# A change to a kernel

A Trainium2 kernel in raw Bass. Each change is traced through the code before it is run; then its result is given, and at the end why.

## The inputs

From the reference program:

~~~python
D_MODEL = 1024
BATCH = 1
SEQ = 512
DEPTH = 2
HEAD_DIM = 64
Q_BLOCK = 128
EPS = 1e-6
NEG_INF = -1e30
A_HEADS = 8
A_PATTERNS = ((128, 1), (512, 4), (2048, 16))
B_HEADS = 4
B_DK = 64
B_DV = 128
B_GATE_RANK = 16
B_GATE_TAU = 16.0
B_CHUNK = 64
C_HEADS = 8
C_KV_HEADS = 2
C_WINDOW = 128
D_HEADS = 8
D_Q_RANK = 384
D_KV_RANK = 256
D_NOPE = 64
D_ROPE = 32
D_V = 64
ROPE_BASE = 10000.0
D_FF = -(-8 * D_MODEL // (3 * 256)) * 256
L0_IN_SIZES = (A_HEADS * HEAD_DIM, A_HEADS * HEAD_DIM, A_HEADS * HEAD_DIM,
               B_HEADS * B_DK, B_HEADS * B_DK, B_HEADS * B_DV, B_HEADS * B_DV, B_GATE_RANK)
L0_IN = sum(L0_IN_SIZES)
L0_MIX = A_HEADS * HEAD_DIM + B_HEADS * B_DV
L1_IN_SIZES = (C_HEADS * HEAD_DIM, C_KV_HEADS * HEAD_DIM, C_KV_HEADS * HEAD_DIM,
               D_Q_RANK, D_KV_RANK, D_ROPE)
L1_IN = sum(L1_IN_SIZES)
L1_MIX = C_HEADS * HEAD_DIM + D_HEADS * D_V
N_EVEN = (DEPTH + 1) // 2
N_ODD = DEPTH // 2
GRID_W = 64
CTX_LEN = 256
N_MIXERS = 2
def setup_inputs(seed=0):
    out = dict(first_inputs(seed))
    for name, value in second_inputs(seed + 1).items():
        if name != "x":
            out[name + "_2"] = value
    return out
def setup_inputs(seed=0):
    import zlib
    import numpy as np
    out = dict(_drawn_inputs(seed))
    spreads = {}
    factors = {'norm_ffn_post': 3.097,
     'gla_norm': 3.304,
     'mla_q_norm': 8.0,
     'mla_kv_norm': 7.469,
     'ctx_2': 2.899,
     'c_ctx_2': 3.631,
     'norm1_g_2': 2.757,
     'norm2_g_2': 3.103,
     'ga_b_in_2': 8.0,
     'ga_ln_g_2': 8.0,
     'ga_ln_b_2': 8.0,
     'ga_b_s_2': 5.233,
     'ga_b_out_2': 8.0,
     'rw_w1_2': 8.0,
     'rw_w2_2': 8.0,
     'rw_a0_2': 3.274,
     'rw_a1_2': 6.447,
     'rw_a2_2': 6.36,
     'rw_k_k_2': 172.128,
     'rw_k_a_2': 2.945,
     'rw_ln_g_2': 6.78,
     'rw_ln_b_2': 62.059,
     'moe_b_grp_2': 8.0,
     'moe_b_exp_2': 8.0,
     'swa_sinks': 24.155}
    for name, (base, spread) in spreads.items():
        noise = np.random.default_rng([zlib.crc32(name.encode()), seed]).standard_normal(out[name].shape)
        drawn = base * np.exp(spread * noise) if base else spread * noise
        out[name] = jnp.asarray(drawn.astype(out[name].dtype))
    for name, factor in factors.items():
        out[name] = (out[name] * factor).astype(out[name].dtype)
    return out
~~~

## The kernel

This version passes the check below. Parts that the changes do not touch are left out, as marked.

~~~python
import math
from contextlib import ExitStack
import numpy as np
import concourse.bass as bass
from concourse import mybir
F32 = mybir.dt.float32
F32R = mybir.dt.float32r
I32 = mybir.dt.int32
ACT = mybir.ActivationFunctionType
ALU = mybir.AluOpType
AX = mybir.AxisListType
P = 128
D = 1024
SEQ = 512
CTX = 256
ALL = SEQ + CTX
KD = D // P
NT = SEQ // P
NA = ALL // P
BANK = 512
EPS = 1e-6
class Stage:
# ... lines 23 to 29 left out
    def sb(self, name, shape, dt=F32):
        return self.stack.enter_context(self.nc.sbuf_tensor(f"{self.name}_{name}", shape, dt))
    def ps(self, name, shape, dt=F32):
        return self.stack.enter_context(self.nc.psum_tensor(f"{self.name}_{name}", shape, dt))
    def sem(self, name):
        s = self.nc.alloc_semaphore(f"{self.name}_{name}")
        self.sems.append(s)
        return s
    def block(self):
        return self.nc.Block()
# ... lines 40 to 50 left out
    def __init__(self, eng, sem, base=0):
        self.eng, self.sem, self.base, self.n = eng, sem, base, 0
# ... lines 53 to 62 left out
def project(nc, name, hT, n_tok, jobs, const=None, parts=None, mix=None):
# ... lines 64 to 76 left out
        stored, mixed = st.sem("stored"), st.sem("mixed")
# ... lines 78 to 169 left out
            def _(act):
                ends("act", act, nc.scalar, Chain(act, act_step), act_done)
            @block.vector
            def _(dve):
                if mix:
                    h, xx, mu = mix
                    for k in range(len(ks)):
                        nc.vector.scalar_tensor_tensor(out=hT[:, k, :], in0=xx[:, k, :], scalar=mu[:, k:k + 1], in1=h[:, k, :],
                                                       op0=ALU.mult, op1=ALU.add).then_inc(mixed, 1)
                ends("dve", dve, nc.vector, Chain(dve, dve_step), dve_done)
def project_split(nc, name, hT, n_tok, jobs, const=None, parts=None, mix=None):
# ... lines 181 to 184 left out
        w_hi, w_lo = ([st.sb(f"w_{n}{u}", [P, BANK], F32R) for u in range(2)] for n in ("hi", "lo"))
        x_hi, x_lo = ([st.sb(f"x_{n}{u}", [P, hT.shape[2]], F32R) for u in range(2)] for n in ("hi", "lo"))
# ... lines 187 to 192 left out
        stored, mixed = st.sem("stored"), st.sem("mixed")
# ... lines 194 to 262 left out
            def _(pool):
                for t, (c, k) in enumerate(steps):
                    width = jobs[c]["w"].shape[1]
                    pool.wait_ge(w_hi_made, t + 1)
                    nc.gpsimd.tensor_tensor(w_lo[t % 2][:, 0:width], w[t % RAW][:, 0:width], w_hi[t % 2][:, 0:width], ALU.subtract).then_inc(w_lo_made, 1)
# ... lines 268 to 304 left out
def copy_to(dest, columns=None):
    def epi(which, engine, chain, j, n0, ps):
        ps = ps[:, 0:columns or ps.shape[1]]
        if which == "act":
            return engine.activation(dest(j, n0), ps, ACT.Copy)
        return engine.tensor_copy(dest(j, n0), ps)
    return epi
def norm_transpose(nc, name, S, tiles, hT, cols=None, rows=None, h_dram=None, scaled=True, lo=None):
    T = len(tiles)
# ... lines 314 to 413 left out
                def _(sp):
                    for t in range(T):
                        sp.wait_ge(xn_ready, t + 1)
                        sp.dma_start(h_dram[t * P:(t + 1) * P, :], xn[t % 2][:]).then_inc(stored[t % 2], 16)
                    for u in range(min(2, T)):
                        sp.wait_ge(stored[u], 16 * ((T - u + 1) // 2))
def residual_norm(nc, name, S, y, x_tiles, gain_row):
    T = len(x_tiles)
# ... lines 422 to 431 left out
            def _(sp):
                sp.dma_start(row[:], gain_row.partition_broadcast(P)).then_inc(row_loaded, 16)
            @block.scalar
            def _(act):
                steps = Chain(act, act_step)
                for t in range(T):
                    steps.step(nc.scalar.activation(junk[:], y[:, t, :], ACT.Square, accum_out=ss[:, t:t + 1]))
                steps.wait()
                nc.scalar.activation(rms[:], ss[:], ACT.Sqrt, scale=1.0 / D, bias=S.eps6[:, 0:1]).then_inc(rms_ready, 1)
# ... lines 441 to 462 left out
def attention(nc, name, S, qT, kT, v, out, heads, dh, scale, back, group=1, slope0=None, rel=None, extra=None,
              causal=None, sinks=None):
    W = 4 * P
# ... lines 466 to 472 left out
        bias = [st.sb(f"bias{u}", [P, W]) for u in range(2 if causal is None else 1)] * (1 if causal is None else 2)
# ... lines 474 to 630 left out
A_PATTERNS = ((128, 1), (512, 4), (2048, 16))
# ... lines 632 to 634 left out
    count = sum(((delta >= 0) & (delta <= w) & (delta % d == 0)).astype(np.int64) for w, d in A_PATTERNS)
# ... lines 636 to 645 left out
B_HEADS, B_DK, B_DV, B_CHUNK = 4, 64, 128, 64
# ... lines 647 to 654 left out
            def _(act):
                steps = Chain(act, act_step)
                steps.step(nc.scalar.activation(t1[:], zf, ACT.Abs))
                steps.step(nc.scalar.activation(t1[:], t1[:], ACT.Exp, scale=-1.0))
                steps.step(nc.scalar.activation(t1[:], t1[:], ACT.Ln, bias=S.ones[:, 0:1]))
            @block.vector
            def _(dve):
                steps = Chain(dve, dve_step)
                steps.step(nc.vector.tensor_scalar(t2[:], zf, 0.0, 1.0 / 16, ALU.min, ALU.mult))
                dve.wait_ge(act_step, 3)
                steps.step(nc.vector.scalar_tensor_tensor(out=t1[:], in0=t1[:], scalar=-1.0 / 16, in1=t2[:], op0=ALU.mult, op1=ALU.add))
            @block.sync
            def _(sp):
                sp.wait_ge(dve_step, 2)
                sp.dma_start(log_a.rearrange("(t p) c -> p t c", p=P), t1[:].rearrange("p (t c) -> p t c", t=NT)).then_inc(stored, 16)
                sp.wait_ge(stored, 16)
# ... lines 671 to 682 left out
        o, gate = st.sb("o", [P, NT, B_DV]), st.sb("gate", [P, NT, B_DV])
# ... lines 684 to 693 left out
        A, V = 12, 20
# ... lines 695 to 818 left out
def swiglu_up(nc, name, h_hi, h_lo, w_gate_up, guT, cond, ada_w, ada, spare):
    AC = ada_w.shape[1] // (FT + 2)
    assert AC * (FT + 2) == ada_w.shape[1]
    with Stage(nc, name) as st:
        w = st.sb("w", [P, 2, KD, P])
        w_hi, w_lo = ([st.sb(f"w_{n}{u}", [P, 2, KD, P], F32R) for u in range(2)] for n in ("hi", "lo"))
# ... lines 825 to 835 left out
        with st.block() as block:
# ... lines 837 to 871 left out
            def _(pool):
                with pool.Fori(0, FT // 2) as i:
                    for u in range(2):
                        for g in range(2):
                            pool.wait_ge(hi_made, 4 * i + 2 * u + g + 1)
                            nc.gpsimd.tensor_tensor(w_lo[u][:, g], w[:, g], w_hi[u][:, g], ALU.subtract).then_inc(lo_made, 1)
            @block.scalar
            def _(act):
# ... lines 880 to 884 left out
                def gate(s, u):
# ... lines 886 to 897 left out
            def _(dve):
                dve.sem_inc(multiplied, AHEAD)
                def ada_terms(c, u, k0):
                    dve.wait_ge(ada_loaded[u], 16 * k0 + 16)
                    for n in range(TERMS):
                        k, which = n // 2, n % 2
                        dst, src = ada[:, which, bass.ds(c * AC, AC)], ada_buf[u][:, k, :]
# ... lines 905 to 921 left out
D_HEADS, D_NOPE, D_ROPE = 8, 64, 32
# ... lines 923 to 929 left out
def mla_heads(nc, name, S, q, kv, k_rope, cos, sin, qT_d, kT_d, v_d):
    half = D_ROPE // 2
    HQ = D_NOPE + D_ROPE
    with Stage(nc, name) as st:
# ... lines 934 to 948 left out
        with st.block() as block:
            @block.sync
            def _(sp):
# ... lines 952 to 955 left out
                for g in range(G):
                    sp.wait_ge(emptied[g % 2], g // 2 + 1)
                    dst = qT_d if g < D_HEADS else kT_d
# ... lines 959 to 963 left out
            def _(pool):
                for t in range(NT):
                    nc.gpsimd.tensor_copy(kk[:, t, :, 0:D_NOPE], kv4[:, t, :, 0:D_NOPE]).then_inc(pool_step, 1)
# ... lines 967 to 1000 left out
            def _(act):
                for g in range(0, G, 2):
                    empty("act", nc.scalar, act, g)
# ... lines 1004 to 1019 left out
            def _(sp):
                for dst, src in pairs:
                    sp.dma_start(dst, src).then_inc(loaded, 16)
                sp.wait_ge(loaded, 16 * len(pairs))
def gated_ffn(nc, name, S, x_tiles, hT, gcol, post_row, w_gate_up, w_down, ada_w, modulate):
    with ExitStack() as mem:
        guT = mem.enter_context(nc.sbuf_tensor(name + "_guT", [P, FT, SEQ], F32))
        with ExitStack() as mem2:
            h_hi, h_lo = (mem2.enter_context(nc.sbuf_tensor(f"{name}_h_{n}", [P, KD, SEQ], F32R)) for n in ("hi", "lo"))
            norm_transpose(nc, name + "n", S, x_tiles, h_hi, cols=[(gcol, None)] * NT, lo=h_lo)
            ada = mem2.enter_context(nc.sbuf_tensor(name + "_ada", [P, 2, N_MOD * D], F32))
# ... lines 1031 to 1047 left out
def dram(nc, name, shape, dt=F32):
    return nc.dram_tensor(name, shape, dt, kind="Internal").ap()
FIRST_COLS = (("norm_mix_pre", 2 * KD), ("norm_ffn_pre", 2 * KD), ("mla_q_norm", 3), ("mla_kv_norm", 2))
def first_block(nc, S, a, x_tiles, hT, mods):
# ... lines 1052 to 1056 left out
    mixed = dram(nc, "mixed0", [SEQ, D])
    norm_transpose(nc, "n0", S, x_tiles, hT, cols=[(c["norm_mix_pre"][:, 0:KD], None)] * NT)
# ... lines 1059 to 1062 left out
    with ExitStack() as mem:
        def sb(n, shape):
            return mem.enter_context(nc.sbuf_tensor(n, shape, F32))
# ... lines 1066 to 1069 left out
        jobs = [dict(w=w[:, 512 * n:512 * n + 512], mode="F", epi=copy_to(lambda j, n0, n=n: qka[:, 4 * n + j, :]),
                     stores=[(qk_a[8 * n:8 * n + 8].rearrange(two, u=2), qka[:, 4 * n:4 * n + 4])]) for n in range(2)]
# ... lines 1072 to 1091 left out
    with ExitStack() as mem:
        def sb(n, shape):
            return mem.enter_context(nc.sbuf_tensor(n, shape, F32))
# ... lines 1095 to 1132 left out
E_GROUPS, E_PER, N_EXP, HID = 4, 8, 32, 512
def modulation(nc, name, S, ada, bias_cols, gcol, cols, mods):
    N = N_MOD * KD
    with Stage(nc, name) as st:
        sums = st.sb("sums", [P, 2, N])
        rows = [st.sb(f"rows{w}", [N, P]) for w in range(2)]
        p_sum = [st.ps(f"p_sum{w}", [P, N]) for w in range(2)]
        p_row = [st.ps(f"p_row{w}", [N, P]) for w in range(2)]
        summed, biased, turned, copied, dve_step, stored = (st.sem(n) for n in ("summed", "biased", "turned", "copied", "dve_step", "stored"))
# ... lines 1142 to 1163 left out
            def _(act):
                for w in range(2):
                    act.wait_ge(turned, w + 1)
                    nc.scalar.activation(rows[w][:], p_row[w][:], ACT.Copy).then_inc(copied, 1)
            @block.sync
            def _(sp):
                for w in range(2):
                    sp.wait_ge(copied, w + 1)
                    sp.dma_start(mods[w].rearrange("(k p) -> k p", p=P), rows[w][:]).then_inc(stored, 16)
                sp.wait_ge(stored, 32)
# ... lines 1174 to 1179 left out
            def _(sp):
                sp.dma_start(g[:], g_row.partition_broadcast(P)).then_inc(loaded, 16)
                for w in range(len(out)):
                    sp.dma_start(out[w][0], mods[w, 4 * D:5 * D].partition_broadcast(P)).then_inc(loaded, 16)
                    sp.dma_start(out[w][1], mods[w, 3 * D:4 * D].partition_broadcast(P)).then_inc(loaded, 16)
                sp.wait_ge(loaded, 16 * (1 + 2 * len(out)))
            @block.vector
            def _(dve):
                steps = Chain(dve, dve_step)
                dve.wait_ge(loaded, 16 * (1 + 2 * len(out)))
                for w in range(len(out)):
                    steps.mark(nc.vector.scalar_tensor_tensor(out=out[w][0], in0=out[w][0], scalar=1.0, in1=g[:], op0=ALU.add, op1=ALU.mult))
                steps.wait()
def gated_residual(x_tile, gate_row, tmp):
    def epi(which, engine, chain, j, n0, ps):
        chain.step(engine.tensor_tensor(tmp[:, j % 2], ps, gate_row(j), ALU.mult))
        return engine.tensor_tensor(x_tile(j), x_tile(j), tmp[:, j % 2], ALU.add)
    return epi
def spatial_gate(nc, name, S, uT, v, ln_cols, w_sT, b_s):
    gain, shift = ln_cols
    with Stage(nc, name) as st:
# ... lines 1201 to 1208 left out
        normed, mixed, emptied, gated = st.sem("normed"), st.sem("mixed"), st.sem("emptied"), st.sem("gated")
        dve_step, var_ready, rms_ready, scale_ready = st.sem("dve_step"), st.sem("var_ready"), st.sem("rms_ready"), st.sem("scale_ready")
        nb = W_GMLP // BANK
        with st.block() as block:
            @block.sync
            def _(sp):
                sp.dma_start(ws[:], w_sT).then_inc(ws_loaded, 16)
                sp.dma_start(offset[:], b_s.partition_broadcast(P)).then_inc(bs_loaded, 16)
            @block.vector
            def _(dve):
# ... lines 1219 to 1243 left out
                def gate(t):
# ... lines 1245 to 1261 left out
            def _(act):
                for t in range(NA):
                    act.wait_ge(var_ready, t + 1)
                    nc.scalar.activation(rms[:], mv[:, 1:2], ACT.Sqrt, bias=S.eps[:, 1:2]).then_inc(rms_ready, 1)
                    act.wait_ge(scale_ready, t + 1)
                    nc.scalar.activation(v[:, t, :], v[:, t, :], ACT.Identity, scale=rstd[:, t % 2:t % 2 + 1],
                                         bias=centre[:, t % 2:t % 2 + 1]).then_inc(normed, 1)
            @block.gpsimd
            def _(pool):
                for t in range(NA):
                    for q in range(4):
                        n = 4 * t + q
                        pool.wait_ge(emptied, n + 5)
                        u = uT[:, 4 * q:4 * q + 4, t * P:(t + 1) * P]
                        nc.gpsimd.tensor_tensor(u, u, gates[n % 4][:], ALU.mult).then_inc(gated, 1)
# ... lines 1277 to 1295 left out
RING = 6
def route(nc, name, S, logits, T, spill_pairs, a, dest, weight, table, experts, y):
    n_pairs = BASE_PAIRS + spill_pairs
    n_spill = 2 * spill_pairs
    M = 2 * T - 1
    with Stage(nc, name) as st:
        def sb(n, shape, dt=F32):
            return st.sb(n, shape, dt)
        rank4, rank8 = sb("rank4", [P, 4]), sb("rank8", [P, 8])
        before, column = sb("before", [P, P]), sb("column", [P, 1])
# ... lines 1306 to 1313 left out
        first = sb("first", [P, T])
# ... lines 1315 to 1317 left out
        steps_of, base, spill = sb("steps", [P, M]), sb("base", [P, N_EXP]), sb("spill", [P, N_EXP])
# ... lines 1319 to 1365 left out
            def _(act):
                act.wait_ge(shifted, 1)
                nc.scalar.activation(ge[:], gd[:], ACT.Exp).then_inc(exp_ready, 1)
                act.wait_ge(differed, 1)
                nc.scalar.activation(ediff[:], diff[:], ACT.Exp).then_inc(exp_ready, 1)
# ... lines 1371 to 1450 left out
            def _(sp):
                for s in range(RING):
                    for half in range(2):
                        sp.dma_start(ring[:, s, half], slot_source(s, half, w_gu, w_d)).then_inc(slot_loaded[s], 16)
def experts_run(nc, name, S, spill_pairs, table, experts, h, w_gu, w_d, y, ring, slot_loaded):
# ... lines 1456 to 1459 left out
    with Stage(nc, name) as st:
        erow = st.sb("experts", [1, n_spill + 1], I32)
        rows = st.sb("rows", [P, 1], I32)
        xg, xT = st.sb("xg", [P, D]), st.sb("xT", [P, KD, P])
        sg, act_in = st.sb("gate", [P, HID]), st.sb("gated", [P, HID])
# ... lines 1465 to 1480 left out
        with st.block() as block:
# ... lines 1482 to 1576 left out
            def _(act):
                spilled = spilled_pairs(act)
                act.sem_inc(y_copied[0], 1)
                def pair(i):
# ... lines 1581 to 1589 left out
                    nc.scalar.activation(yo[:, 0:BANK], p_y[0][:], ACT.Copy).then_inc(y_copied[0], 1)
# ... lines 1591 to 1596 left out
            def _(dve):
                spilled = spilled_pairs(dve)
                dve.sem_inc(gated, 1)
                dve.sem_inc(y_copied[1], 1)
                def pair(i):
# ... lines 1602 to 1608 left out
                    nc.vector.tensor_copy(yo[:, BANK:D], p_y[1][:]).then_inc(y_copied[1], 1)
# ... lines 1610 to 1616 left out
    T = len(tiles)
# ... lines 1618 to 1624 left out
            def _(sp):
                for w, (_, gate_row) in enumerate(streams):
                    sp.dma_start(row[w][:], gate_row.partition_broadcast(P)).then_inc(loaded, 16)
# ... lines 1628 to 1657 left out
def moe(nc, name, S, a, layer, streams, hT, mods):
    tiles = [(t, w) for ts, w in streams for t in ts]
    T = len(tiles)
# ... lines 1661 to 1668 left out
    with ExitStack() as mem:
        def sb(n, shape, dt=F32):
            return mem.enter_context(nc.sbuf_tensor(f"{name}_{n}", shape, dt))
        dest, weight = sb("dest", [P, 2, T], I32), sb("weight", [P, 2, T])
        with ExitStack() as mem1:
            ring = mem1.enter_context(nc.sbuf_tensor(f"{name}_ring", [P, RING, 2, 2, D], F32))
            first_weights(nc, name + "w", ring, slot_loaded, w_gu, w_d)
            with ExitStack() as mem2:
                rows = [[mem2.enter_context(nc.sbuf_tensor(f"{name}_row{w}{n}", [P, D], F32)) for n in range(2)] for w in range(len(streams))]
# ... lines 1678 to 1688 left out
        S.fetched = S.pool_sems[layer][3:5]
        combine(nc, name + "c", S, [(ts, mods[w, 5 * D:6 * D]) for ts, w in streams], dest, weight, y)
def gmlp(nc, S, a, x_tiles, c_tiles, hT, mods):
    with ExitStack() as mem:
        def sb(n, shape):
            return mem.enter_context(nc.sbuf_tensor("gm_" + n, shape, F32))
# ... lines 1695 to 1701 left out
                def epi(which, engine, chain, j, n0, ps):
                    f = 4 * c + j
                    return engine.activation(uT[:, f, n0:n0 + ps.shape[1]], ps, ACT.Gelu, bias=bias_u[:, f:f + 1])
                return epi
            def epi_v(c):
                def epi(which, engine, chain, j, n0, ps):
                    return engine.activation(v[:, j, c * BANK:(c + 1) * BANK], ps, ACT.Gelu)
# ... lines 1709 to 1716 left out
        W = BANK
# ... lines 1718 to 1727 left out
def second_block_a(nc, S, a, x_tiles, c_tiles, hT, mods):
    cols = S.mod_cols[0]
# ... lines 1730 to 1751 left out
HEADS, HK = 16, 64
# ... lines 1753 to 1755 left out
GRID = 64
LEVELS = 5
LOG_DECAY = -math.exp(-0.5)
def token_shift(nc, name, hT, xx):
    rows = SEQ // GRID
# ... lines 1761 to 1790 left out
def backward(x):
    return x.rearrange("p (c t) -> p c t", t=CH)[:, ::-1, :]
def chunked(x):
    return x.rearrange("p (c t) -> p c t", t=CH)
def rwkv_scan(nc, name, S, a, kF, rF, sgF, aF, vS, yS, bS):
# ... lines 1796 to 1807 left out
    with Stage(nc, name) as st:
        sb = st.sb
# ... lines 1810 to 1813 left out
        cols_all = sb("cols", [P, HEADS, 4])
# ... lines 1815 to 1827 left out
        T = sb("T", [P, STEPS, CH])
# ... lines 1829 to 1849 left out
        lo, hi = slice(0, HK), slice(HK, P)
# ... lines 1851 to 1865 left out
        def cols(h, c):
            return cols_all[:, h, c:c + 1]
        LAST = HEADS - 1
        with st.block() as block:
            @block.sync
            def _(sp):
                for dst, src in ((masks, a["rw_masks"]), (join, a["rw_join"]), (eye, a["rw_eye"]), (keep, a["rw_keep"]),
                                 (cols_all, a["rw_cols"].rearrange("h p c -> p h c"))):
                    sp.dma_start(dst[:], src).then_inc(s["const_loaded"], 16)
                def load(h):
                    hs = slice(h * HK, h * HK + HK)
                    for z, rows in ((0, lo), (1, hi)):
                        for dst, src in ((k2, kF), (r2, rF), (sg, sgF), (aa, aF)):
                            sp.dma_start(dst[rows, :], src[z][hs, :]).then_inc(s["loaded"], 16)
                def load_v(h):
                    for z, rows in ((0, lo), (1, hi)):
                        sp.dma_start(vs[h % 2][rows, :, :], vS[z].rearrange("s t c -> t s c")[:, :, h * HK:h * HK + HK]).then_inc(v_loaded[h % 2], 16)
                def store(d, src, h, sem):
                    for z, rows in ((0, lo), (1, hi)):
                        sp.dma_start(d[z].rearrange("(c t) n -> t c n", t=CH)[:, :, h * HK:h * HK + HK], src[rows, :, :]).then_inc(sem, 16)
# ... lines 1886 to 1942 left out
            def _(act):
                A = nc.scalar.activation
                def walk_x(w, j):
                    act.wait_ge(s["x_ready"], w * STEPS + j + 1)
                    A(X[:], x_psum, ACT.Copy).then_inc(s["x_copied"], 1)
                def walk_sa(w, j):
                    act.wait_ge(s["sa_ready"], w * STEPS + j + 1)
                    A(SA[:], sa_psum, ACT.Copy).then_inc(s["sa_copied"], 1)
                def exps(*of):
                    for dst, rows, src, sign in of:
                        A(dst[rows, :], src[rows, :], ACT.Exp, scale=sign).then_inc(s["exp_ready"], 1)
                def factor_part(h, slot):
                    if slot == 0:
                        act.wait_ge(s["loaded"], h * 16 * LOADS + 16 * LOADS)
                        A(lw[:], sg[:], ACT.Copy, scale=LOG_DECAY).then_inc(s["lw_ready"], 1)
                        A(sq[:], k2[:], ACT.Square, scale=cols(h, 0)).then_inc(s["sq_ready"], 1)
                    if slot == 2:
                        act.wait_ge(s["ss_ready"], h + 1)
                        A(nrm[:], ss_bank, ACT.Sqrt, bias=S.eps[:, 3:4]).then_inc(s["nrm_ready"], 1)
                    if slot == 5:
                        act.wait_ge(s["g_ready"], h + 1)
                        A(em[:], cs(L)[:, :, CH - 1], ACT.Exp, scale=0.5).then_inc(s["exp_ready"], 1)
# ... lines 1965 to 1970 left out
                def body(h, walk, ahead):
                    u = h % 2
                    for g in range(NG):
# ... lines 1974 to 1977 left out
                        for n, dst in enumerate((bT[u], kT[u])):
                            act.wait_ge(s["tr_ready"], h * 2 * NG + 2 * g + n + 1)
                            A(dst[:, g4, :], quad(tr_bank[n]), ACT.Copy).then_inc(s["tr_copied"], 1)
                        act.wait_ge(s["t0_ready"], h * NG + g + 1)
                        A(T[:, g4, :], quad(t0_bank), ACT.Copy).then_inc(s["t0_copied"], 1)
                    def copy_z(n):
# ... lines 1984 to 1986 left out
                        A(Z[n % 2][:], quad(z_bank[n % 2]), ACT.Copy).then_inc(s["z_copied"], 1)
# ... lines 1988 to 2004 left out
            def _(dve):
# ... lines 2006 to 2019 left out
                def factor_part(c, h, slot):
# ... lines 2021 to 2039 left out
                    if slot in (8, 9):
                        dve.wait_ge(s["rb_ready"], 2 * h + slot - 7)
                        part = slice((slot - 8) * H2, (slot - 7) * H2)
                        V.scalar_tensor_tensor(out=kk[:, part], in0=k2[:, part], scalar=cols(h, 0), in1=rb_bank, op0=ALU.mult, op1=ALU.mult).then_inc(s["kk_made"], 1)
# ... lines 2044 to 2062 left out
                def body(h, walk, ahead):
# ... lines 2064 to 2087 left out
                    V.tensor_tensor(yb[:], vs[u][:, CSTEPS:, :], bon[:].rearrange("p (c o) -> p c o", o=1).broadcast_to([P, lat, HK]), ALU.mult).then_inc(s["bonus_done"], 1)
# ... lines 2089 to 2259 left out
def rwkv_join(nc, name, S, a, yS, bS, gate, out):
    with Stage(nc, name) as st:
        y = [[st.sb(f"y{n}{u}", [P, D]) for n in range(4)] for u in range(2)]
        gain, shift = st.sb("gain", [P, D]), st.sb("shift", [P, D])
        g = [st.sb(f"gate{u}", [P, D]) for u in range(2)]
# ... lines 2265 to 2268 left out
        pool_step, summed, bonus_ready = st.sem("pool_step"), st.sem("summed"), st.sem("bonus_ready")
        def hv(x):
            return x[:].rearrange("p (h c) -> p h c", c=HK)
        def per_head(x):
            return x[:].rearrange("p (h o) -> p h o", o=1).broadcast_to([P, HEADS, HK])
        SV = 7
        with st.block() as block:
            @block.sync
            def _(sp):
                sp.dma_start(gain[:], a["rw_ln_g_2"].partition_broadcast(P)).then_inc(const_loaded, 16)
                sp.dma_start(shift[:], a["rw_ln_b_2"].partition_broadcast(P)).then_inc(const_loaded, 16)
                for t in range(NT):
                    if t >= 2:
                        sp.wait_ge(dve_step, SV * (t - 1))
                    rows = slice(t * P, (t + 1) * P)
                    for n, src in ((0, yS[0]), (2, bS[0])):
                        sp.dma_start(y[t % 2][n][:], src[rows, :]).then_inc(loaded[t % 2], 16)
# ... lines 2286 to 2289 left out
                    sp.dma_start(g[t % 2][:], gate[rows, :]).then_inc(loaded[t % 2], 16)
            @block.scalar
            def _(act):
                for t in range(NT):
                    act.wait_ge(centred, t + 1)
                    nc.scalar.activation(sq[:], y[t % 2][0][:], ACT.Square).then_inc(squared, 1)
                    act.wait_ge(var_ready, t + 1)
                    nc.scalar.activation(rms[:], var[:], ACT.Sqrt, scale=1.0 / HK, bias=S.eps[:, 2:3]).then_inc(rms_ready, 1)
            @block.gpsimd
            def _(pool):
                pool.wait_ge(const_loaded, 32)
                c = Chain(pool, pool_step)
                for t in range(NT):
                    y0, y1, b0, b1 = y[t % 2]
                    pool.wait_ge(loaded[t % 2], 112 * (t // 2 + 1))
                    nc.gpsimd.tensor_tensor(y0[:], y0[:], y1[:], ALU.add).then_inc(summed, 1)
# ... lines 2306 to 2308 left out
            def _(dve):
                V = nc.vector
                dve.wait_ge(const_loaded, 32)
                for t in range(NT):
# ... lines 2313 to 2315 left out
                    dve.wait_ge(summed, t + 1)
                    c.step(V.tensor_reduce(mean[:], hv(y0), AX.X, ALU.add))
                    c.step(V.tensor_scalar(mean[:], mean[:], 1.0 / HK, None, ALU.mult))
# ... lines 2319 to 2321 left out
                    dve.wait_ge(rms_ready, t + 1)
                    c.step(V.reciprocal(rms[:], rms[:]))
                    c.step(V.tensor_tensor(hv(y0), hv(y0), per_head(rms), ALU.mult))
                    c.step(V.tensor_tensor(y0[:], y0[:], gain[:], ALU.mult))
                    dve.wait_ge(bonus_ready, t + 1)
                    c.step(V.tensor_tensor(y0[:], y0[:], b0[:], ALU.add))
                    c.step(V.tensor_tensor(out[:, t, :], y0[:], g[t % 2][:], ALU.mult))
                    while c.n < SV:
# ... lines 2330 to 2335 stand in the diff
    at = 0
    for n, w in RW_COLS:
        c[n] = S.rw_cols[:, at:at + w]
        at += w
    cols = S.mod_cols[1]
    norm_transpose(nc, "sn1", S, c_tiles + x_tiles, hT, cols=[cols[1]] * (NA - NT) + [cols[0]] * NT)
    kF, sgF, aF = ([dram(nc, f"rw_{n}{z}", [D, ALL]) for z in range(2)] for n in ("k", "sg", "a"))
    rF = [dram(nc, f"rw_r{z}", [D, SEQ]) for z in range(2)]
    vS = [dram(nc, f"rw_v{z}", [STEPS, CH, D]) for z in range(2)]
    yS, bS = ([dram(nc, f"rw_{n}{z}", [SEQ, D]) for z in range(2)] for n in ("y", "bon"))
    gate = dram(nc, "rw_gate", [SEQ, D])
    parts = ((0, CTX), (CTX, SEQ))
# ... lines 2348 to 2354 stand in the diff
        def both_orders(fwd, bwd, lead):
            def epi(which, engine, chain, j, n0, ps):
                w = ps.shape[1]
                o = slice(n0 - lead, n0 - lead + w)
                copy = (lambda d, s_: engine.activation(d, s_, ACT.Copy)) if which == "act" else engine.tensor_copy
                copy(fwd(j)[:, o], ps)
                return copy(backward(bwd(j)[:, o]), chunked(ps))
            return epi
        def rows(t, q):
            return t.rearrange(fdram, p=P)[:, 4 * q:4 * q + 4, :]
        with ExitStack() as m2:
            f, b = (m2.enter_context(nc.sbuf_tensor(f"rw_rf{z}", [P, KD, SEQ], F32)) for z in range(2))
            project_split(nc, "rp0", mix, SEQ, [dict(w=a["rw_wr_2"][:, q * BANK:(q + 1) * BANK], mode="F",
                                              epi=both_orders(lambda j, q=q: f[:, 4 * q + j, :], lambda j, q=q: b[:, 4 * q + j, :], CTX),
                                              stores=[(rows(d, q), x[:, 4 * q:4 * q + 4]) for d, x in zip(rF, (f, b))]) for q in range(2)],
                    parts=parts[1:], mix=mixed(0))
        with ExitStack() as m2:
            f, b = (m2.enter_context(nc.sbuf_tensor(f"rw_kf{z}", [P, KD, ALL], F32)) for z in range(2))
            project_split(nc, "rp2", mix, ALL, [dict(w=a["rw_wk_2"][:, q * BANK:(q + 1) * BANK], mode="F",
                                              epi=both_orders(lambda j, q=q: f[:, 4 * q + j, :], lambda j, q=q: b[:, 4 * q + j, :], 0),
                                              stores=[(rows(d, q), x[:, 4 * q:4 * q + 4]) for d, x in zip(kF, (f, b))]) for q in range(2)],
                    parts=parts, mix=mixed(2))
        with ExitStack() as m2:
            v = m2.enter_context(nc.sbuf_tensor("rw_vt", [P, NA, D], F32))
            def v_stores(o):
                out = [(vS[0].rearrange("(q s) t c -> (s t) q c", s=2)[:, :, o], v[:, :, o])]
                for j in range(STEPS):
                    step = CSTEPS - 1 - j if j < CSTEPS else STEPS - 1 - (j - CSTEPS)
                    out.append((vS[1][step][:, o], v[CH * (j % 2):CH * (j % 2) + CH, j // 2, o]))
                return out
# ... lines 2385 to 2420 stand in the diff
    with ExitStack() as mem:
        o = mem.enter_context(nc.sbuf_tensor("rw_o", [P, NT, D], F32))
        row = mem.enter_context(nc.sbuf_tensor("rw_gaterow", [P, D], F32))
        tmp = mem.enter_context(nc.sbuf_tensor("rw_tmp", [P, 2, BANK], F32))
        rwkv_join(nc, "rwj", S, a, yS, bS, gate, o)
        load_all(nc, "rwl", [(row[:], mods[0, 2 * D:3 * D].partition_broadcast(P))])
        norm_transpose(nc, "rwt", S, [o[:, t, :] for t in range(NT)], hT, scaled=False)
        project_split(nc, "rwo", hT[:, :, 0:SEQ], SEQ, [dict(w=a["rw_wo_2"][:, q * BANK:(q + 1) * BANK], mode="T", eng="dve",
                                         epi=gated_residual(lambda j, q=q: x_tiles[j][:, q * BANK:(q + 1) * BANK], lambda j, q=q: row[:, q * BANK:(q + 1) * BANK], tmp)) for q in range(2)])
    return hT
def final_norm(nc, S, x_tiles, gain, out):
    T = len(x_tiles)
    with Stage(nc, "fin") as st:
# ... lines 2434 to 2438 left out
        with st.block() as block:
            @block.sync
            def _(sp):
                sp.dma_start(row[:], gain.partition_broadcast(P)).then_inc(row_loaded, 16)
                for t in range(T):
                    sp.wait_ge(scaled, t + 1)
                    sp.dma_start(out[t * P:(t + 1) * P, :], y[:, t, :]).then_inc(stored, 16)
                sp.wait_ge(stored, 16 * T)
            @block.scalar
            def _(act):
                steps = Chain(act, act_step)
                for t in range(T):
                    steps.step(nc.scalar.activation(junk[:], x_tiles[t], ACT.Square, accum_out=ss[:, t:t + 1]))
                nc.scalar.activation(rms[:], ss[:], ACT.Sqrt, scale=1.0 / D, bias=S.eps6[:, 0:1]).then_inc(rms_ready, 1)
            @block.vector
            def _(dve):
                steps = Chain(dve, dve_step)
                dve.wait_ge(rms_ready, 1)
                steps.step(nc.vector.reciprocal(rstd[:], rms[:]))
                dve.wait_ge(row_loaded, 16)
                for t in range(T):
                    nc.vector.scalar_tensor_tensor(out=y[:, t, :], in0=x_tiles[t], scalar=rstd[:, t:t + 1], in1=row[:], op0=ALU.mult, op1=ALU.mult).then_inc(scaled, 1)
def second_block_b(nc, S, a, x_tiles, c_tiles, hT, mods, out):
    hT = rwkv(nc, S, a, x_tiles, c_tiles, hT, mods[1])
    moe(nc, "moe1", S, a, 1, ((x_tiles, 0),), hT, mods[1])
# ... lines 2464 to 2471 stand in the diff
    return out
def network(nc, a, out):
    Stage.zeroed = []
    S = Shared()
    with ExitStack() as mem:
        def sb(n, shape):
            return mem.enter_context(nc.sbuf_tensor(n, shape, F32))
        S.ring_sems = [[nc.alloc_semaphore(f"slot_loaded{l}{n}") for n in range(RING)] for l in range(2)]
        S.pool_sems = [[nc.alloc_semaphore(f"pool_dma{l}{n}") for n in range(7)] for l in range(2)]
        S.ident, S.ones, S.eps = sb("identity", [P, P]), sb("ones", [P, P]), sb("epsilons", [P, 4])
        S.eps6 = S.eps[:, 0:1]
        S.first_cols, S.second_cols, S.rw_cols = sb("first_columns", [P, 37]), sb("second_columns", [P, 64]), sb("rwkv_columns", [P, 88])
        mod_cols = sb("mod_columns", [P, 2, 4, KD])
        S.mod_cols = [[(mod_cols[:, l, 0], mod_cols[:, l, 1]), (mod_cols[:, l, 2], mod_cols[:, l, 3])] for l in range(2)]
        S.ada_cols, S.cond = sb("ada_columns", [P, 2, N_MOD * KD]), sb("condition", [P, KD, 2])
        S.rw_norm1 = S.rw_cols[:, 10 * KD:11 * KD]
        x = sb("x", [P, NT, D])
        hT_mem = ExitStack()
        taken = []
        def take_hT():
            taken.append(1)
            return hT_mem.enter_context(nc.sbuf_tensor(f"hT{len(taken)}", [P, KD, ALL], F32))
        S.take_hT, S.free_hT = take_hT, hT_mem.close
# ... lines 2495 to 2498 left out
        with Stage(nc, "cond") as st:
# ... lines 2500 to 2502 left out
                def _(act):
                    nc.scalar.activation(S.cond[:], S.cond[:], ACT.Silu).then_inc(done, 1)
                    act.wait_ge(done, 1)
        x_tiles = [x[:, t, :] for t in range(NT)]
        with ExitStack() as first:
            first_block(nc, S, a, x_tiles, first.enter_context(nc.sbuf_tensor("first_hT", [P, KD, SEQ], F32)), mods)
        xc = hT_mem.enter_context(nc.sbuf_tensor("xc", [P, NA - NT, D], F32))
        c_tiles = [xc[:, t, :] for t in range(NA - NT)]
        hT = take_hT()
# ... lines 2512 to 2514 left out
        hT_mem.close()
def kernel(**inputs):
# ... lines 2517 to 2524 left out
    a = {n: nc.dram_tensor(f"in_{n}_dram", v.shape, mybir.dt.from_np(v.dtype), kind="ExternalInput").ap() for n, v in arrays.items()}
    out = nc.dram_tensor("out_0_dram", (1, SEQ, D), F32, kind="ExternalOutput").ap()
# ... lines 2527 to 2529 left out
~~~

## The check

Each version is built for the chip and then run in the instruction-level simulator with its race detector on. The run must end, and the outputs must be finite and agree with the reference within bounds. A version can fail by a data race, a semaphore race, a deadlock, NaN or inf, wrong values, a read of memory that it has not written, or a refusal by the build. The simulator fills memory that was never written with NaN and refuses most reads of bytes that still belong to an earlier tile.

## Change 1, to the kernel above

~~~diff
--- before.py
+++ after.py
@@ -2330,6 +2330,141 @@
                         c.mark(V.nop())
                     c.wait()
                     assert c.n == SV, c.n
+def rwkv_gates(nc, name, S, a, hT, xx, c, sgF, aF, gate):
+    RK = 160
+    MIX, RING = 4, 4
+    LOW = ("w", "a", "g")
+    MU = {"w": 1, "a": 4, "g": 5}
+    with Stage(nc, name) as st:
+        first = {n: st.sb(f"first_{n}", [P, KD, w]) for n, w in (("w", P), ("a", P), ("g", RK))}
+        second = {n: st.sb(f"second_{n}", [P, D]) for n in ("w", "a")}
+        second_g = st.sb("second_g", [P, 2, D])
+        mix = [st.sb(f"mix{n}", [P, ALL]) for n in range(MIX)]
+        low = {n: st.sb(f"low_{n}", [P, ALL]) for n in ("w", "a")}
+        low_g = st.sb("low_g", [P, 2, SEQ])
+        f = [[st.sb(f"f{z}{n}", [P, 2, ALL]) for n in range(2)] for z in range(2)]
+        gt = st.sb("gt", [P, NT, D])
+        ring = [st.ps(f"ring{n}", [P, 2 * BANK]) for n in range(RING)]
+        first_loaded = {n: st.sem(f"first_loaded_{n}") for n in LOW}
+        second_loaded = {n: st.sem(f"second_loaded_{n}") for n in LOW}
+        mixed, mix_used, low_summed = (st.sem(n) for n in ("mixed", "mix_used", "low_summed"))
+        low_ready = {n: st.sem(f"low_ready_{n}") for n in LOW}
+        summed, squashed, copied = st.sem("summed"), st.sem("squashed"), st.sem("copied")
+        f_stored, g_stored = [st.sem(f"f_stored{n}") for n in range(2)], st.sem("g_stored")
+        lo, hi = slice(0, HK), slice(HK, P)
+        LEAD = BANK - CTX
+        slots = [("w", d, z) for d in range(KD) for z in range(2)]
+        slots += [("g", j, q) for j in range(NT) for q in range(2)]
+        slots += [("a", d, z) for d in range(KD) for z in range(2)]
+        by_act = [k != "g" for k, _, _ in slots]
+        def read_of(s):
+            return ("act", sum(by_act[:s + 1])) if by_act[s] else ("dve", s + 1 - sum(by_act[:s + 1]))
+        with st.block() as block:
+            @block.sync
+            def _(sp):
+                for n, src in (("w", "rw_w1_2"), ("a", "rw_a1_2"), ("g", "rw_g1_2")):
+                    sp.dma_start(first[n][:], a[src].rearrange("(k p) n -> p k n", p=P)).then_inc(first_loaded[n], 16)
+                for n, src in (("w", "rw_w2_2"), ("a", "rw_a2_2")):
+                    sp.dma_start(second[n][:], a[src]).then_inc(second_loaded[n], 16)
+                sp.dma_start(second_g[:, 0, :], a["rw_g2_2"][0:P, :]).then_inc(second_loaded["g"], 16)
+                sp.dma_start(second_g[0:RK - P, 1, :], a["rw_g2_2"][P:RK, :]).then_inc(second_loaded["g"], 16)
+                def store_f(which, dst):
+                    for d in range(0, KD, 2):
+                        n = which * (KD // 2) + d // 2
+                        sp.wait_ge(squashed, 4 * n + 4)
+                        for z in range(2):
+                            sp.dma_start(dst[z].rearrange("(k p) t -> p k t", p=P)[:, d:d + 2, :], f[z][n % 2][:]).then_inc(f_stored[n % 2], 16)
+                store_f(0, sgF)
+                sp.wait_ge(copied, 2 * NT)
+                sp.dma_start(gate.rearrange("(t p) c -> p t c", p=P), gt[:]).then_inc(g_stored, 16)
+                store_f(1, aF)
+                sp.wait_ge(g_stored, 16)
+                for n in range(2):
+                    sp.wait_ge(f_stored[n], 16 * KD)
+            @block.vector
+            def _(dve):
+                for i, n in enumerate(LOW):
+                    o = slice(CTX if n == "g" else 0, ALL)
+                    for k in range(KD):
+                        m = i * KD + k
+                        if m >= MIX:
+                            dve.wait_ge(mix_used, m - MIX + 1)
+                        mu = c["mu"][:, MU[n] * KD + k:MU[n] * KD + k + 1]
+                        nc.vector.scalar_tensor_tensor(out=mix[m % MIX][:, o], in0=xx[:, k, o], scalar=mu, in1=hT[:, k, o],
+                                                       op0=ALU.mult, op1=ALU.add).then_inc(mixed, 1)
+                    if i == 1:
+                        dve.wait_ge(low_summed, 2)
+                        nc.vector.tensor_copy(low["a"][:], ring[1][:, LEAD:]).then_inc(low_ready["a"], 1)
+                for s, (kind, j, q) in enumerate(slots):
+                    if kind == "g":
+                        dve.wait_ge(summed, s + 1)
+                        nc.vector.tensor_copy(gt[:, j, q * BANK:(q + 1) * BANK], ring[s % RING][:, 0:BANK]).then_inc(copied, 1)
+            @block.scalar
+            def _(act):
+                A = nc.scalar.activation
+                act.wait_ge(low_summed, 1)
+                A(low["w"][:], ring[0][:, LEAD:], ACT.Tanh).then_inc(low_ready["w"], 1)
+                act.wait_ge(low_summed, 3)
+                A(low_g[:, 0, :], ring[2][:, 0:BANK], ACT.Sigmoid)
+                A(low_g[0:RK - P, 1, :], ring[2][0:RK - P, BANK:], ACT.Sigmoid).then_inc(low_ready["g"], 1)
+                for s, (kind, d, z) in enumerate(slots):
+                    if kind == "g":
+                        continue
+                    n = (kind == "a") * (KD // 2) + d // 2
+                    if n >= 2 and d % 2 == 0 and z == 0:
+                        act.wait_ge(f_stored[n % 2], 32 * (n // 2))
+                    act.wait_ge(summed, s + 1)
+                    base = c["w0" if kind == "w" else "a0"][:, z * KD + d:z * KD + d + 1]
+                    dst, ps = f[z][n % 2][:, d % 2, :], ring[s % RING]
+                    if z == 0:
+                        A(dst, ps[:, LEAD:], ACT.Sigmoid, bias=base).then_inc(squashed, 1)
+                    else:
+                        A(backward(dst[:, 0:CTX]), chunked(ps[:, LEAD:BANK]), ACT.Sigmoid, bias=base)
+                        A(backward(dst[:, CTX:]), chunked(ps[:, BANK:]), ACT.Sigmoid, bias=base).then_inc(squashed, 1)
+            @block.tensor
+            def _(pe):
+                for i, n in enumerate(LOW):
+                    pe.wait_ge(first_loaded[n], 16)
+                    for k in range(KD):
+                        m = i * KD + k
+                        pe.wait_ge(mixed, m + 1)
+                        x, flags = mix[m % MIX], dict(start=(k == 0), stop=(k == KD - 1))
+                        if n == "g":
+                            nc.tensor.matmul(ring[i][:, 0:BANK], first[n][:, k, 0:P], x[:, CTX:], **flags)
+                            mm = nc.tensor.matmul(ring[i][0:RK - P, BANK:], first[n][:, k, P:RK], x[:, CTX:], **flags)
+                        else:
+                            nc.tensor.matmul(ring[i][:, BANK:], first[n][:, k, :], x[:, CTX:], **flags)
+                            mm = nc.tensor.matmul(ring[i][:, LEAD:BANK], first[n][:, k, :], x[:, 0:CTX], **flags)
+                        mm.then_inc(mix_used, 1)
+                    pe.wait_ge(mix_used, (i + 1) * KD)
+                    pe.sem_inc(low_summed, 1)
+                def free(s):
+                    if s >= RING:
+                        which, count = read_of(s - RING)
+                        pe.wait_ge(squashed if which == "act" else copied, count)
+                for s, (kind, d, z) in enumerate(slots):
+                    if s in (0, 2 * KD, 2 * KD + 2 * NT):
+                        pe.wait_ge(low_ready[kind], 1)
+                        pe.wait_ge(second_loaded[kind], 32 if kind == "g" else 16)
+                    if s == 0:
+                        pe.wait_ge(low_ready["a"], 1)
+                        pe.wait_ge(low_ready["g"], 1)
+                    if kind == "g":
+                        free(s)
+                        rows = slice(d * P, (d + 1) * P)
+                        cols = slice(z * BANK, (z + 1) * BANK)
+                        nc.tensor.matmul(ring[s % RING][:, 0:BANK], low_g[:, 0, rows], second_g[:, 0, cols], start=True, stop=False)
+                        nc.tensor.matmul(ring[s % RING][:, 0:BANK], low_g[0:RK - P, 1, rows], second_g[0:RK - P, 1, cols],
+                                         start=False, stop=True).then_inc(summed, 1)
+                    elif z == 0:
+                        free(s)
+                        free(s + 1)
+                        for o in (slice(0, CTX), slice(CTX, ALL)):
+                            for u, r in enumerate((lo, hi)):
+                                mm = nc.tensor.matmul(ring[(s + u) % RING][:, LEAD + o.start:LEAD + o.stop], second[kind][r, d * P:(d + 1) * P],
+                                                      low[kind][r, o], start=True, stop=True)
+                                if o.start:
+                                    mm.then_inc(summed, 1)
 RW_COLS = (("mu", 6 * KD), ("w0", 2 * KD), ("a0", 2 * KD), ("norm1", KD))
 def rwkv(nc, S, a, x_tiles, c_tiles, hT, mods):
     c = {}
@@ -2348,7 +2483,8 @@
     fdram = "(k p) t -> p k t"
     with ExitStack() as mem:
         xx = mem.enter_context(nc.sbuf_tensor("rw_xx", [P, KD, ALL], F32))
-        mix = mem.enter_context(nc.sbuf_tensor("rw_mix", [P, KD, ALL], F32))
+        mix_mem = ExitStack()
+        mix = mix_mem.enter_context(nc.sbuf_tensor("rw_mix", [P, KD, ALL], F32))
         token_shift(nc, "rws", hT, xx)
         def mixed(j):
             return hT, xx, c["mu"][:, j * KD:(j + 1) * KD]
@@ -2385,36 +2521,8 @@
             project_split(nc, "rp3", mix, ALL, [dict(w=a["rw_wv_2"][:, q * BANK:(q + 1) * BANK], mode="T",
                                               epi=copy_to(lambda j, n0, q=q: v[:, j, q * BANK:(q + 1) * BANK]),
                                               stores=v_stores(slice(q * BANK, (q + 1) * BANK))) for q in range(2)], mix=mixed(3))
-        for j, n, func, w1, w2, base, outF in ((1, "w", ACT.Tanh, "rw_w1_2", "rw_w2_2", c["w0"], sgF), (4, "a", ACT.Copy, "rw_a1_2", "rw_a2_2", c["a0"], aF)):
-            with ExitStack() as m2:
-                low = [m2.enter_context(nc.sbuf_tensor(f"rw_low{n}{z}", [HK, 1, ALL], F32)) for z in range(2)]
-                f = [m2.enter_context(nc.sbuf_tensor(f"rw_out{n}{z}", [P, KD, ALL], F32)) for z in range(2)]
-                def squash(z, func=func):
-                    def epi(which, engine, chain, j, n0, ps):
-                        return engine.activation(low[z][:, 0, n0:n0 + ps.shape[1]], ps, func)
-                    return epi
-                def sigmoid(z, q, base=base):
-                    def epi(which, engine, chain, j, n0, ps):
-                        d = 4 * q + j
-                        o = slice(n0, n0 + ps.shape[1])
-                        bias = base[:, z * KD + d:z * KD + d + 1]
-                        if z == 0:
-                            return engine.activation(f[0][:, d, o], ps, ACT.Sigmoid, bias=bias)
-                        return engine.activation(backward(f[1][:, d, o]), chunked(ps), ACT.Sigmoid, bias=bias)
-                    return epi
-                project(nc, f"rl{n}", mix, ALL, [dict(w=a[w1][z], mode="F", eng="act", epi=squash(z)) for z in range(2)], parts=parts, mix=mixed(j))
-                project(nc, f"ro{n}", low[0], ALL, [dict(w=a[w2][z][:, q * BANK:(q + 1) * BANK], x=low[z], mode="F", eng="act", epi=sigmoid(z, q),
-                                                        stores=[(rows(outF[z], q), f[z][:, 4 * q:4 * q + 4])]) for z in range(2) for q in range(2)], parts=parts)
-        with ExitStack() as m2:
-            low = m2.enter_context(nc.sbuf_tensor("rw_glow", [P, 2, SEQ], F32))
-            g = m2.enter_context(nc.sbuf_tensor("rw_gt", [P, NT, D], F32))
-            def squash_g(which, engine, chain, j, n0, ps):
-                return engine.activation(low[0:ps.shape[0], j, 0:SEQ], ps, ACT.Sigmoid)
-            project(nc, "rg1", mix, SEQ, [dict(w=a["rw_g1_2"], mode="F", eng="act", epi=squash_g)], parts=parts[1:], mix=mixed(5))
-            project(nc, "rg2", low, SEQ, [dict(w=a["rw_g2_2"][:, q * BANK:(q + 1) * BANK], mode="T",
-                                              epi=copy_to(lambda j, n0, q=q: g[:, j, q * BANK:(q + 1) * BANK]),
-                                              stores=[(gate.rearrange("(t p) c -> p t c", p=P)[:, :, q * BANK:(q + 1) * BANK], g[:, :, q * BANK:(q + 1) * BANK])])
-                                         for q in range(2)])
+        mix_mem.close()
+        rwkv_gates(nc, "rg", S, a, hT, xx, c, sgF, aF, gate)
     S.free_hT()
     rwkv_scan(nc, "scan", S, a, kF, rF, sgF, aF, vS, yS, bS)
     hT = S.take_hT()
@@ -2464,8 +2572,12 @@
     final_norm(nc, S, x_tiles, a["final_g_2"], out)
 def rwkv_layout(inp):
     g = lambda n: np.asarray(inp[n])
-    out = {n: np.ascontiguousarray(g(n)[0]) for n in ("rw_wr_2", "rw_wk_2", "rw_wv_2", "rw_wo_2", "rw_w1_2", "rw_w2_2", "rw_a1_2", "rw_a2_2", "rw_g1_2", "rw_g2_2", "rw_ln_g_2", "rw_ln_b_2")}
+    out = {n: np.ascontiguousarray(g(n)[0]) for n in ("rw_wr_2", "rw_wk_2", "rw_wv_2", "rw_wo_2", "rw_g1_2", "rw_g2_2", "rw_ln_g_2", "rw_ln_b_2")}
     out["final_g_2"] = np.ascontiguousarray(g("final_g_2"))
+    for n in ("rw_w1_2", "rw_a1_2"):
+        out[n] = np.ascontiguousarray(np.concatenate([g(n)[0, 0], g(n)[0, 1]], 1))
+    for n in ("rw_w2_2", "rw_a2_2"):
+        out[n] = np.ascontiguousarray(np.concatenate([g(n)[0, 0], g(n)[0, 1]], 0))
     out["rwkv_cols"] = np.concatenate([columns(g("rw_mu_2")), columns(g("rw_w0_2")), columns(g("rw_a0_2")), columns(g("norm1_g_2")[1])], 1)
     per = np.stack([g("rw_k_k_2")[0].reshape(HEADS, HK), g("rw_k_a_2")[0].reshape(HEADS, HK), g("rw_r_k_2")[0], g("rw_r_k_2")[0]], 2)
     out["rw_cols"] = np.ascontiguousarray(np.concatenate([per, per], 1))
~~~

### Trace

1. Hunks in order.
   - Hunk 1 adds `rwkv_gates`, one Stage with first, second, mix, low, f and gt in SBUF, four PSUM tiles `ring` of [128, 1024], 18 semaphores, and streams on sync, vector, scalar and tensor.
   - Hunk 2 puts `rw_mix` on its own `mix_mem` stack.
   - Hunk 3 removes four projects with their waits, closes `mix_mem` and calls `rwkv_gates`.
   - Hunk 4 lays out w1/a1 side by side as [1024, 128] and w2/a2 stacked as [128, 1024].

2. Space. Stage bytes per partition are first 13312, second 8192, second_g 8192, mix 12288, low 6144, low_g 4096, f 24576 and gt 16384, together 93184. With hT and xx (24576 each), x (16384), xc (8192) and a few KiB of columns this is near 170 KiB, well under about 208 KiB. PSUM is 4 × 4 KiB, exactly 8 banks. No PSUM tensor held across stages is printed. `mix_mem` was entered after xx and closes after every m2, so the release is last in, first out.

3. Low phase, operands. `ring[i][:, BANK:]` is the second bank of tile i, and `ring[i][:, LEAD:BANK]` is columns 256 to 511 of the first. Could one start flag wipe the other's partial sum? The PSUM page of the Trainium skill limits the clear to one 2 KiB bank, and the two groups sit in different banks. For g the outputs are bank 0 of `ring[2]` and 32 partitions of bank 1. Each is a separate group.

4. Mix rotation. m=0..3 write without a wait. m=4 waits `mix_used` ≥ 1, m=12 waits 9 and m=23 waits 20. `mm.then_inc(mix_used, 1)` sits on the second matmul of k, and matmuls complete in program order, so the first one has also read its operand. PE waits `mixed` ≥ m+1. For g, DVE writes columns 256:768 and PE reads `x[:, CTX:]`, the same columns. The mu indices 1, 4, 5 are those of the removed `mixed(j)` calls.

5. Can the DVE wait for `low_summed` ≥ 2 block the mixes that PE needs? It stands after m=15. PE needs only m ≤ 15 to reach `mix_used` 16 and post the second increment. ACT's wait of 3 comes after tanh and needs only the g mixes, which DVE makes after its copy. No cycle arises.

6. Low results. ACT reads `ring[0]` while PE writes `ring[1]`; DVE reads `ring[1]` while PE writes `ring[2]`: no shared bank. `low_summed` is raised by `pe.sem_inc` only after `pe.wait_ge(mix_used, (i + 1) * KD)`, so it follows completion rather than dispatch. The two g sigmoids share one increment on the later one; ScalarE's queue is strict FIFO, so the increment covers both. Partitions 32+ of `low_g[:, 1]` stay unwritten, but every read uses `0:RK - P`.

7. Does the second phase overwrite a ring tile still being read? At s=0 PE waits `low_ready` for w, a and g, so all three low tiles have been drained; `ring[3]` was never used.

8. `free` by hand.
   - s=4: `read_of(0)` gives squashed 1, and `free(5)` gives squashed 2.
   - s=16 (g): read_of(12) gives squashed 13.
   - s=20: read_of(16) gives copied 17−16=1.
   - s=24: read_of(20), (21) give copied 5 and 6.
   - s=28: read_of(24) gives squashed 17.
   - s=38: read_of(34), (35) give squashed 27 and 28.

   All are right, as a z=1 slot increments only on its second activation.

9. `summed`. For a z=0 slot the loop visits o=0:256 (no increment, `o.start` is 0), then o=256:768, where u=0 raises s+1 and u=1 raises s+2. ACT waits s+1 for each. The g slots increment once each: s=16 makes 17, s=23 makes 24, and slot 24 then makes 25. DVE and ACT wait for those values.

10. Row tiles. lo (rows 0 to 63) and hi (rows 64 to 127) matmuls may run together. The skill's PSUM page forbids different row tiles on one bank at once. At s=0 the outputs are ring0 bank 0, ring1 bank 0, ring0 bank 1, ring1 bank 1, all distinct; the next pair uses rings 2 and 3, and any reuse waits for a reader. Operands start at partition 64 on both sides for hi, which is legal. The g pair uses K=128, then K=32 from partition 0, in one bank. The 128-row matmul occupies all row groups, so the second is not beside it in a disjoint tile, and PE completes in order; accumulation flags are start then stop. That closes.

11. f buffers. Slots give four `squashed` per n, so sync waits 4 at n=0, 16 at n=3, 20 at n=4 and 32 at n=7. ACT before refilling waits `f_stored[n % 2]` ≥ 32·(n//2): n=2 32, n=4 64, n=7 96. Each n adds two DMAs of 16. Can a later store fill an earlier count? Stores of n+2 need activations that waited for the full earlier count, so no. The final wait is 16·8=128, four stores of 32 per parity.

12. Sync order. After w stores it waits `copied` ≥ 8, stores gate, then stores a. ACT at n=4 and 5 needs only stores n ≤ 3, already issued; at n=6 it needs store 4, which needs `copied` 8 and squashed 20. Neither waits on n=6. For their ring tiles, PE's g slots need ACT slots 12 to 15 and DVE copies only. No loop of waits closes.

13. Weight loads. `second_loaded["g"]` gets two DMAs and PE waits 32; each other load has its own semaphore and a wait of 16. PE waits at slots 0, 16 and 24, matching the kind changes.

14. Values. Columns 0:64 of w1 are z=0, so low rows 0:64 are z=0, and the stacked w2 has z=0 in rows 0:64. The bias is z·KD+d as before. z=1 writes `backward` separately over the context and the latent, as the removed code did over `parts`. In the g product, `low_g[:, 0, rows]` selects 128 tokens and gives [token, channel], fitting `gt[:, j, ...]`. Store shapes are [128, 2, 768] on both sides.

15. Removed waits. The old projects' stores into sgF, aF and gate are replaced by the final waits on g_stored and f_stored. The mix reuse depends on `project_split` finishing its block; its lines are left out, though the matmuls must have ended before its printed stores can be made.

16. Weighing. No fault was found. The riskiest new access is the reuse of ring tiles by paired row-tiled matmuls, closed by `free(s)` with `free(s + 1)` and the three `low_ready` waits at s=0. The forecast is that the version passes, with residual risk in unseen Stage and builder details.

Verdict before the run: it passes the check (chance of passing: 88 in 100).

### Result

The version passed the check. It also gave the right result on a Trainium2 chip.

## Why change 1 passed

A near version failed with a semaphore race:

~~~text
SemaphoreRace: Activation (I-18579) waits for semaphore $131 rg_f_stored >= 32, which can be met by SP (I-18460) (incremented it to 16), SP (I-18461) (incremented it to 32) and also by SP (I-18463) (incremented it to 48), SP (I-18464) (incremented it to 64): on hardware the wait may pass after either.
~~~

From that version to this one:

~~~diff
--- before.py
+++ after.py
@@ -2348,8 +2348,8 @@
         first_loaded = {n: st.sem(f"first_loaded_{n}") for n in LOW}
         second_loaded = {n: st.sem(f"second_loaded_{n}") for n in LOW}
-        mixed, mix_used, low_summed, low_ready = (st.sem(n) for n in ("mixed", "mix_used", "low_summed", "low_ready"))
+        mixed, mix_used, low_summed = (st.sem(n) for n in ("mixed", "mix_used", "low_summed"))
         low_ready = {n: st.sem(f"low_ready_{n}") for n in LOW}
         summed, squashed, copied = st.sem("summed"), st.sem("squashed"), st.sem("copied")
-        f_stored, g_stored = st.sem("f_stored"), st.sem("g_stored")
+        f_stored, g_stored = [st.sem(f"f_stored{n}") for n in range(2)], st.sem("g_stored")
         lo, hi = slice(0, HK), slice(HK, P)
         LEAD = BANK - CTX
@@ -2374,5 +2374,5 @@
                         sp.wait_ge(squashed, 4 * n + 4)
                         for z in range(2):
-                            sp.dma_start(dst[z].rearrange("(k p) t -> p k t", p=P)[:, d:d + 2, :], f[z][n % 2][:]).then_inc(f_stored, 16)
+                            sp.dma_start(dst[z].rearrange("(k p) t -> p k t", p=P)[:, d:d + 2, :], f[z][n % 2][:]).then_inc(f_stored[n % 2], 16)
                 store_f(0, sgF)
                 sp.wait_ge(copied, 2 * NT)
@@ -2380,5 +2380,6 @@
                 store_f(1, aF)
                 sp.wait_ge(g_stored, 16)
-                sp.wait_ge(f_stored, 16 * 2 * KD)
+                for n in range(2):
+                    sp.wait_ge(f_stored[n], 16 * KD)
             @block.vector
             def _(dve):
@@ -2412,5 +2413,5 @@
                     n = (kind == "a") * (KD // 2) + d // 2
                     if n >= 2 and d % 2 == 0 and z == 0:
-                        act.wait_ge(f_stored, 32 * (n - 1))
+                        act.wait_ge(f_stored[n % 2], 32 * (n // 2))
                     act.wait_ge(summed, s + 1)
                     base = c["w0" if kind == "w" else "a0"][:, z * KD + d:z * KD + d + 1]
~~~

The place most easily broken is the reuse of the two `f` buffers. ScalarE refills `f[z][n % 2]` while earlier stores may still be reading it. The near version had one `f_stored` and waited `32 * (n - 1)`, so 32 at n=2.

SP issues the n=1 stores after `squashed` 8 without waiting for the n=0 stores to complete. The message shows this: 32 can be met by I-18460 and I-18461, likely the n=0 pair, or by I-18463 and I-18464, likely the n=1 pair. The DMA page explains why this is real: each transfer's engines finish independently, and two DMAs in flight on one semaphore can fill each other's count. The refill could then overwrite data being stored; that version on a chip is not run.

Now `.then_inc(f_stored[n % 2], 16)` counts each parity alone, and `act.wait_ge(f_stored[n % 2], 32 * (n // 2))` asks for 32 at n=2. The next increments of `f_stored[0]` come from the n=2 stores. These wait for `squashed` 12, which ScalarE reaches only after passing that wait. The final waits of `16 * KD` = 128 match eight DMAs per parity.

The deciding rule, one semaphore per in-flight slot, comes from the DMA page and agrees with the message.

The trace in hindsight. The forecast was right. Step 11 decided it: it asked whether a later store can fill an earlier count and closed that with the `squashed` gate, though step 16 named the ring reuse as riskiest. Step 15 infers the end of the reads of `rw_mix` from left-out `project_split` lines, and step 2 rests on PSUM tensors not printed. The passing simulator and chip runs settle those doubts for this version, as well as the left-out Stage details.

To carry over. When a change double-buffers DMA stores, check whether stores of the other slot can be in flight on the same semaphore. If so, and their increments are ordered neither after the reuse wait nor after the increments it counts, a semaphore per slot removes the race, with the slot's next store issued after that wait or after the increments it counts.
